# A change to a kernel

A Trainium2 kernel in raw Bass. Each change is traced through the code before it is run; then its result is given, and at the end why.

## The inputs

From the reference program:

~~~python
D_MODEL = 1024
BATCH = 1
SEQ = 256
DEPTH = 1
DEC_BATCH = 1
DEC_SEQ = 512
PAST_LEN = 128
HEAD_DIM = 64
N_ATTN_HEADS = 8
ATTN_WIDTH = N_ATTN_HEADS * HEAD_DIM
HYENA_WIDTH = D_MODEL - ATTN_WIDTH
HYENA_ORDER = 2
SHORT_CONV = 3
FILTER_EMB = 33
FILTER_BANDS = (FILTER_EMB - 1) // 2
FILTER_HIDDEN = 64
FAST_DECAY_PCT = 0.3
SLOW_DECAY_PCT = 1.5
DECAY_TARGET = 1e-2
DILATED_PATTERNS = ((128, 1), (512, 4), (2048, 16))
N_EXPERTS = 16
EC_CAPACITY = 2
D_EXPERT = 2816
NORM_EPS = 1e-6
MASK_VALUE = -1e30
IN_WIDTH = 3 * ATTN_WIDTH + 3 * HYENA_WIDTH
kernel_name = 'hymba_longnet_hyena_ec_encoder'
_drawn_inputs = setup_inputs
def setup_inputs(seed: int = 0) -> dict:
    key = jax.random.key(seed)
    ks = jax.random.split(key, 24)
    nrm = lambda k, shape, scale: jax.random.normal(k, shape, jnp.float32) * scale
    gain = lambda k, shape: 1.0 + 0.02 * jax.random.normal(k, shape, jnp.float32)
    return {
        'x_prompt': nrm(ks[0], (BATCH, SEQ, D_MODEL), 1.0),
        'x_sample': nrm(ks[1], (DEC_BATCH, DEC_SEQ, D_MODEL), 1.0),
        'norm_mix_g': gain(ks[2], (DEPTH, D_MODEL)),
        'w_in': nrm(ks[3], (DEPTH, D_MODEL, IN_WIDTH), D_MODEL ** -0.5),
        'short_w': nrm(ks[4], (DEPTH, SHORT_CONV, 3 * HYENA_WIDTH), SHORT_CONV ** -0.5),
        'short_b': nrm(ks[5], (DEPTH, 3 * HYENA_WIDTH), 0.02),
        'filt_w1': nrm(ks[6], (DEPTH, FILTER_EMB, FILTER_HIDDEN), FILTER_EMB ** -0.5),
        'filt_b1': nrm(ks[7], (DEPTH, FILTER_HIDDEN), 0.1),
        'filt_w2': nrm(ks[8], (DEPTH, FILTER_HIDDEN, FILTER_HIDDEN), FILTER_HIDDEN ** -0.5),
        'filt_b2': nrm(ks[9], (DEPTH, FILTER_HIDDEN), 0.1),
        'filt_w3': nrm(ks[10], (DEPTH, FILTER_HIDDEN, FILTER_HIDDEN), FILTER_HIDDEN ** -0.5),
        'filt_b3': nrm(ks[11], (DEPTH, FILTER_HIDDEN), 0.1),
        'filt_w4': nrm(ks[12], (DEPTH, FILTER_HIDDEN, HYENA_ORDER * 2 * HYENA_WIDTH), 0.1 * FILTER_HIDDEN ** -0.5),
        'filt_freq': gain(ks[13], (DEPTH, FILTER_HIDDEN)),
        'hyena_skip': nrm(ks[14], (DEPTH, HYENA_ORDER, HYENA_WIDTH), 1.0),
        'attn_out_g': gain(ks[15], (DEPTH, ATTN_WIDTH)),
        'hyena_out_g': gain(ks[16], (DEPTH, HYENA_WIDTH)),
        'w_out': nrm(ks[17], (DEPTH, D_MODEL, D_MODEL), D_MODEL ** -0.5),
        'norm_ffn_g': gain(ks[18], (DEPTH, D_MODEL)),
        'w_router': nrm(ks[19], (DEPTH, D_MODEL, N_EXPERTS), D_MODEL ** -0.5),
        'w_gate': nrm(ks[20], (DEPTH, N_EXPERTS, D_MODEL, D_EXPERT), D_MODEL ** -0.5),
        'w_up': nrm(ks[21], (DEPTH, N_EXPERTS, D_MODEL, D_EXPERT), D_MODEL ** -0.5),
        'w_down': nrm(ks[22], (DEPTH, N_EXPERTS, D_EXPERT, D_MODEL), D_EXPERT ** -0.5),
        'final_g': gain(ks[23], (D_MODEL,)),
    }
def setup_inputs(seed=0):
    import zlib
    import numpy as np
    out = dict(_drawn_inputs(seed))
    spreads = {}
    factors = {'filt_freq': 6.315,
     'attn_out_g': 4.315,
     'hyena_out_g': 4.484,
     'norm_ffn_g': 4.434,
     'final_g': 2.902}
    for name, (base, spread) in spreads.items():
        noise = np.random.default_rng([zlib.crc32(name.encode()), seed]).standard_normal(out[name].shape)
        drawn = base * np.exp(spread * noise) if base else spread * noise
        out[name] = jnp.asarray(drawn.astype(out[name].dtype))
    for name, factor in factors.items():
        out[name] = (out[name] * factor).astype(out[name].dtype)
    return out
~~~

## The kernel

This version passes the check below. Parts that the changes do not touch are left out, as marked.

~~~python
import math
from contextlib import ExitStack
import numpy as np
import concourse.bass as bass
from concourse import mybir
F32 = mybir.dt.float32
F32R = mybir.dt.float32r
BF16 = mybir.dt.bfloat16
U32 = mybir.dt.uint32
ALU = mybir.AluOpType
ACT = mybir.ActivationFunctionType
AX = mybir.AxisListType
P = 128
D = 1024
KD = D // P
W = 512
HEADS, DH = 8, 64
L_PROMPT, L_SAMPLE = 256, 512
TOKENS = L_PROMPT + L_SAMPLE
TILES = TOKENS // P
FIRST_TILE = (0, L_PROMPT // P)
GROUP_LEN = (L_PROMPT, L_SAMPLE)
# ... lines 23 to 25 left out
FILTER_EMB, FILTER_HID, ORDER = 33, 64, 2
EXPERTS, FF = 16, 2816
CAP_SAMPLE, CAP_PROMPT = 2 * L_SAMPLE // EXPERTS, 2 * L_PROMPT // EXPERTS
SLOTS = CAP_SAMPLE + CAP_PROMPT
BIAS_OFF = L_SAMPLE - P
BIAS_W = L_SAMPLE + BIAS_OFF
CHUNK = 2
CW = CHUNK * P
CHUNKS = FF // CW
UNITS_PER_EXPERT = 3 * CHUNKS
UNIT_W = D * CW // P
W_RAW = 4
RAW_RING, SPLIT_RING = 11, 3
# ... lines 39 to 45 left out
def unit_at(n):
    if n < 2:
        return "gu"[n], 0, 0
    m, kind = divmod(n - 2, 3)
# ... lines 50 to 52 left out
def group_of(tile):
    return 0 if tile < FIRST_TILE[1] else 1
def encoder(nc, t, out_prompt, out_sample):
    xn_dram = nc.dram_tensor("xn_rows", [TOKENS, D], F32).ap()
    y_dram = nc.dram_tensor("y_rows", [TOKENS, D], F32).ap()
    with ExitStack() as ctx:
        def sem(name):
            return ctx.enter_context(nc.semaphore(name))
        def region(name, kb, size_kb, dt=F32):
            return nc.alloc_sbuf_tensor_at(name, [P, int(size_kb * KB)], dt, offset=SBUF_BASE + int(kb * 1024))
        xreg = region("xreg", 0, 24)
        hreg = region("hreg", 24, 24)
# ... lines 65 to 79 left out
        ident = sb("ident", [P, P])
# ... lines 81 to 90 left out
        def view(reg, kb, shape, parts=P, dt=None):
            n = int(np.prod(shape))
            start = int(kb * KB)
            v = reg[0:parts, start:start + n]
            names = "abcd"[:len(shape)]
            if len(shape) == 1:
                return v
            return v.rearrange("p (" + " ".join(names) + ") -> p " + " ".join(names),
                               **{c: s for c, s in zip(names[:-1], shape[:-1])})
        x = view(xreg, 0, (TILES, D))
        x_early = view(breg, 36, (TILES, D))
        hT = view(hreg, 0, (KD, TOKENS))
# ... lines 103 to 131 left out
        kf = [view(breg, 54, (4, 1, W)), view(breg, 76, (4, 2, W))]
        uraw = [view(breg, 76 + 4 * s, (TOKENS + 4,)) for s in range(2)]
        uc = [view(breg, 84 + 4 * s, (TOKENS + 2,)) for s in range(2)]
        zsel = view(breg, 95, (2, P))
        ab = [view(hreg, 16, (2, 2, W)), view(hreg, 0, (2, 4, W))]
        ysum = [view(hreg, 16, (4, 1, W)), view(hreg, 0, (4, 2, W))]
        odd_sums = view(xreg, 16, (2, 2, W))
        uspec = view(wreg, 8, (4, W))
        w4 = view(wreg, 0, (2, ORDER, W), FILTER_HID)
        w4b_skip = view(gbc, 0, (ORDER, W), FILTER_HID + 1)
        raw = [breg[:, s * UNIT_W:(s + 1) * UNIT_W] for s in range(RAW_RING)]
        sp_unit = [[split[:, (2 * s + part) * UNIT_W:(2 * s + part + 1) * UNIT_W] for part in range(2)]
                   for s in range(SPLIT_RING)]
        def by_rows(unit, kind):
            return unit.rearrange("p (k c) -> p k c", c=(D if kind == "d" else CW))
        xg = view(xreg, 0, (D,), SLOTS)
        ysc = view(xreg, 4, (D,), SLOTS)
        xeT = [xe_split[:, part * KD * SLOTS:(part + 1) * KD * SLOTS].rearrange("p (k s) -> p k s", k=KD)
               for part in range(2)]
        hsT = [ht_split[:, part * CHUNK * SLOTS:(part + 1) * CHUNK * SLOTS].rearrange("p (j s) -> p j s", j=CHUNK)
# ... lines 152 to 164 stand in the diff
        idx_scatter = view(xreg, 22.5, (1,), SLOTS).bitcast(U32)
        gate_now = view(xreg, 22.75, (1,), SLOTS)
        yfin = view(hreg, 0, (TILES, D))
        bank = [ctx.enter_context(nc.psum_tensor(f"bank{i}", [P, 512], F32)) for i in range(8)]
        def cols(b, n, w, parts=P):
            return bank[b][0:parts, 0:n * w].rearrange("p (n w) -> p n w", n=n)
        x_in = [sem(f"x_in{i}") for i in range(TILES)]
        ident_in, consts_in, mlp_in, bias_in, gain_in = (
            sem(n) for n in ("ident_in", "consts_in", "mlp_in", "bias_in", "gain_in"))
        w_raw_in = [sem(f"w_raw_in{s}") for s in range(W_RAW)]
        w_hi, w_lo, w_out_in = sem("w_hi"), sem("w_lo"), sem("w_out_in")
        hy_in, w4_in = sem("hyena_tables_in"), sem("w4_in")
        act_step, dve_step = sem("act_step"), sem("dve_step")
        ssq_done, msq_done, root_done = sem("ssq_done"), sem("msq_done"), sem("root_done")
        mlp_mm, mlp_pre, mlp_sin = sem("mlp_mm"), sem("mlp_pre"), sem("mlp_sin")
        h_row, h_turned, h_hi, h_lo = (sem(n) for n in ("h_row", "h_turned", "h_hi", "h_lo"))
        proj_mm, proj_act, proj_dve = sem("proj_mm"), sem("proj_evac_act"), sem("proj_evac_dve")
        v_turned, vt_act, vt_dve = sem("v_turned"), sem("v_row_act"), sem("v_row_dve")
        score_mm, biased, exp_done = sem("score_mm"), sem("biased"), sem("exp_done")
        pt_mm, pt_done, pv_mm, attn_row = sem("pt_mm"), sem("pt_done"), sem("pv_mm"), sem("attn_row")
        pads = sem("pads")
        conv_mid, conv_done, u_turned = sem("conv_mid"), sem("conv_done"), sem("u_turned")
# ... lines 187 to 192 stand in the diff
        xn_row, xn_turned, xn_act, xn_dve, xn_out = (sem(n) for n in ("xn_row", "xn_turned", "xn_evac_act", "xn_evac_dve", "xn_out"))
        logit_mm, logit_off, logit_exp, aff_done = (sem(n) for n in ("logit_mm", "logit_off", "logit_exp", "aff_done"))
        affT_mm, chosen, chosen_mm, chosen_done = (sem(n) for n in ("affT_mm", "chosen", "chosen_mm", "chosen_done"))
        raw_in = [sem(f"raw_in{s}") for s in range(RAW_RING)]
        hi_done, lo_done, unit_mm = sem("hi_done"), sem("lo_done"), sem("unit_mm")
        pool_step, gathered, scattered, gate_set = (sem(n) for n in ("pool_step", "gathered", "scattered", "gate_set"))
        xe_mm, xe_hi, xe_done = sem("xe_mm"), sem("xe_hi"), sem("xe_done")
        silu_done, h_done, h_turned2 = sem("silu_done"), sem("h_done"), sem("expert_h_turned")
        hs_hi, hs_done, ysc_done = sem("hs_hi"), sem("hs_done"), sem("ysc_done")
        yfin_in = [sem(f"yfin_in{i}") for i in range(TILES)]
        fin_row, out_done = sem("fin_row"), sem("out_done")
        N_X, N_MIX, N_HY, N_FFN, N_FIN = 0, 6, 12, 18, 24
        HY = [(0, 0), (1, 0), (0, 1), (1, 1)]
        JOBS = [("A", 0, 0), ("A", 1, 0), ("A", 1, 1), ("K", 0, 0), ("U", 0, 0), ("K", 1, 0), ("K", 1, 1), ("I", 0, 0),
                ("A", 2, 0), ("U", 1, 0), ("U", 1, 1), ("K", 2, 0), ("I", 1, 0),
                ("A", 3, 0), ("A", 3, 1), ("U", 2, 0), ("K", 3, 0), ("K", 3, 1), ("I", 2, 0),
                ("U", 3, 0), ("U", 3, 1), ("I", 3, 0)]
        LAST_A = JOBS.index(("A", 3, 1)) + 1
        def through(kind, q):
            return max(n + 1 for n, job in enumerate(JOBS) if job[:2] == (kind, q))
        def half_tiles(q):
            return GROUP_LEN[HY[q][0]] // P // 2
        def ys_before(q):
            return sum(half_tiles(p) for p in range(q))
# ... lines 217 to 230 left out
        def _(sp):
# ... lines 232 to 241 left out
            sp.dma_start(ident[:, :], t["ident"]).then_inc(ident_in, 16)
# ... lines 243 to 292 left out
            sp.wait_ge(job_read, through("U", 3))
# ... lines 294 to 321 left out
            with sp.Fori(0, EXPERTS - 1) as e:
                for n in range(RAW_RING, RAW_RING + UNITS_PER_EXPERT):
                    kind, c, ahead = unit_at(n)
# ... lines 325 to 341 left out
        def _(pe):
            def filter_layer(n):
# ... lines 344 to 349 left out
                for g in range(2):
                    lo, n_pos = FIRST_TILE[g] * P, GROUP_LEN[g]
                    lhsT = mlp_w[0:FILTER_EMB, 0, :] if n == 0 else mlp_w[:, n, :]
                    rhs = (feats if n == 0 else hid)[:, lo:lo + n_pos]
                    mm = pe.matmul(bank[6 + g][0:FILTER_HID, 0:n_pos], lhsT, rhs, start=True, stop=True)
                mm.then_inc(mlp_mm, 1)
            def turn(rows, b, turned):
                for half in range(2):
                    for k in range(4):
                        mm = pe.transpose(cols(b + half, 4, P)[:, k, :], rows[half][:, k * P:(k + 1) * P], ident[:, :])
# ... lines 360 to 377 left out
            def project_prompt(r):
                for k in range(KD):
                    mm = pe.matmul(bank[2 * (r % 2) + 1][:, 0:L_PROMPT], w_raw[r % W_RAW][:, k, :], hT_prompt[:, k, :],
                                   start=(k == 0), stop=(k == KD - 1))
                mm.then_inc(proj_mm, 1)
            def turn_v(m):
# ... lines 384 to 388 left out
                for i in range(TILES):
                    mm = pe.transpose(cols(4 + 2 * (m % 2) + i // 3, 4, P)[:, i % 3, :],
                                      vT[m % 2][:, i * P:(i + 1) * P], ident[:, :])
                mm.then_inc(v_turned, 1)
            def scores(u):
                tile, head = divmod(u, HEADS)
                tok0, n_keys, _ = attn_cols(tile)
                lo = DH * (head % 2)
# ... lines 397 to 403 left out
            def turn_probs(u):
# ... lines 405 to 408 left out
                for j in range(n_keys // P):
                    mm = pe.transpose(cols(2 + u % 2, 4, P)[:, j, :], p_sb[u % 2][:, j * P:(j + 1) * P], ident[:, :])
                mm.then_inc(pt_mm, 1)
            def times_v(u):
# ... lines 413 to 417 left out
                for j in range(n_keys // P):
                    mm = pe.matmul(bank[4 + tile % 2][:, head * DH:(head + 1) * DH], pT[u % 2][:, j, :],
# ... lines 420 to 442 left out
            def turn_u(r):
# ... lines 444 to 447 left out
                for i in range(TILES):
                    mm = pe.transpose(cols(4 + 2 * (r % 2) + i // 3, 4, P)[:, i % 3, :],
                                      every_second(uc[r % 2], 2 * group_of(i), i), ident[:, :])
                    if i % 3 == 2:
                        mm.then_inc(u_turned, 1)
# ... lines 453 to 465 left out
            for n, (kind, q, at_tile) in enumerate(JOBS):
# ... lines 467 to 472 left out
                if n >= 2:
                    pe.wait_ge(job_read, n - 1)
                if kind == "A":
                    for odd in range(2):
# ... lines 477 to 482 left out
                        mm = pe.matmul(bank[b + 2 * odd + 1][:, :], h_cols, w4[:, 1, o, :], start=True, stop=True)
                if kind in "KU":
                    if kind == "K":
                        pe.wait_ge(job_read, through("A", q))
                    elif o > 0:
                        pe.wait_ge(job_read, through("I", q - 2))
                    for part in range(2):
                        table = fwd[g][:, part + (2 if kind == "K" else 0)]
                        for odd in range(2):
                            for pair in range(halves):
                                i = 2 * pair + odd
                                rhs = ab[g][:, part, i, :] if kind == "K" else uv[:, tile0 + i, :]
                                mm = pe.matmul(bank[b + 2 * part + odd][:, :],
                                               table[:, i, at_tile * P:(at_tile + 1) * P], rhs,
                                               start=(pair == 0), stop=(pair == halves - 1))
                if kind == "I":
                    for f in range(halves):
                        pe.wait_ge(y_done, ys_before(q) + f + 1)
                        for i in range(2 * halves):
                            for part in range(2):
                                mm = pe.matmul(bank[b + i][:, :], inv[g][:, part, f, i * P:(i + 1) * P],
                                               ysum[g][:, 2 * part + i % 2, f, :],
                                               start=(f == 0 and part == 0), stop=(f == halves - 1 and part == 1))
                mm.then_inc(job_mm, 1)
            def turn_four(src, b):
                for k in range(4):
                    mm = pe.transpose(cols(b, 4, P)[:, k, :], src[:, k * P:(k + 1) * P], ident[:, :])
# ... lines 510 to 520 left out
            def project_out(i):
                pe.wait_ge(mix_act, i + 1)
                pe.wait_ge(mix_dve, (i | 1) + 1)
                for half in range(2):
                    if i >= 1:
                        pe.wait_ge(res_done, 2 * i - 1 + half)
                    for k in range(KD):
                        mm = pe.matmul(bank[4 + half][:, :], hT[:, k, i * P:(i + 1) * P], wbuf[1 - half][:, k, :],
                                       start=(k == 0), stop=(k == KD - 1))
                    mm.then_inc(out_mm, 1)
            def turn_xn(i):
                pe.wait_ge(xn_row, 2 * (i + 1))
                if i >= 1:
                    pe.wait_ge(xn_act, i)
                    pe.wait_ge(xn_dve, i)
                turn([attn[:, i, :], uv[:, i, :]], 2, xn_turned)
            def logits(i):
                pe.wait_ge(consts_in, 80)
                pe.wait_ge(xn_act, i + 1)
                pe.wait_ge(xn_dve, i + 1)
                for k in range(KD):
                    mm = pe.matmul(bank[6][:, i * EXPERTS:(i + 1) * EXPERTS], hT[:, k, i * P:(i + 1) * P],
                                   wrt[:, k, :], start=(k == 0), stop=(k == KD - 1))
                mm.then_inc(logit_mm, 1)
# ... lines 545 to 550 stand in the diff
                if i + 2 < TILES:
                    turn_attn(i + 2)
                    turn_hy(i + 2)
                project_out(i)
                if i >= 1:
# ... lines 556 to 569 stand in the diff
                      start=True, stop=True).then_inc(chosen_mm, 1)
            def turn_in():
                for half in range(2):
                    for k in range(4):
                        mm = pe.transpose(cols(6 + half, 4, SLOTS)[:, k, :],
                                          xg[:, (4 * half + k) * P:(4 * half + k + 1) * P], ident[0:SLOTS, 0:SLOTS])
                    mm.then_inc(xe_mm, 1)
# ... lines 577 to 580 left out
            def multiply(n, kind, c, count):
                w_hi, w_lo = (by_rows(sp_unit[n % SPLIT_RING][part], kind) for part in range(2))
                pe.wait_ge(lo_done, count + 1)
                if kind == "d":
                    for j in range(CHUNK):
                        for half in range(2):
                            mm = three_passes(bank[4 + half][0:SLOTS, :], hsT[0][:, j, :], hsT[1][:, j, :],
                                              w_hi[:, j, half * W:(half + 1) * W], w_lo[:, j, half * W:(half + 1) * W],
                                              c == 0 and j == 0, c == CHUNKS - 1 and j == CHUNK - 1)
                else:
                    out = bank["gu".index(kind)][0:SLOTS, 0:CW]
                    for k in range(KD):
                        mm = three_passes(out, xeT[0][:, k, :], xeT[1][:, k, :], w_hi[:, k, :], w_lo[:, k, :],
                                          k == 0, k == KD - 1)
                mm.then_inc(unit_mm, 1)
            def turn_hidden(done):
                pe.wait_ge(h_done, done + 1)
                for j in range(CHUNK):
                    mm = pe.transpose(cols(2, CHUNK, SLOTS)[:, j, :], h_now[:, j * P:(j + 1) * P],
                                      ident[0:SLOTS, 0:SLOTS])
                mm.then_inc(h_turned2, 1)
# ... lines 602 to 619 left out
                    pe.wait_ge(hs_done, m)
                    d = n + 2 if more else n
                    multiply(d, "d", c, count + d)
                    if more:
                        turn_hidden(m)
            pe.sem_inc(xe_mm, 2)
# ... lines 626 to 631 stand in the diff
            with pe.Fori(0, EXPERTS - 1) as e:
                expert(e)
            expert(EXPERTS - 1, last=True)
        @block.scalar
        def _(act):
            def square_sum(src, col, junk):
                if col >= 1:
                    act.wait_ge(ssq_done, col)
                act.activation(junk, src, ACT.Square, accum_out=ssq[:, col:col + 1]).then_inc(ssq_done, 1)
# ... lines 641 to 646 left out
            def h_high(i):
                i0 = i - FIRST_TILE[1]
                if i0 < 0:
                    act.wait_ge(h_turned, 2 * i + 1)
                    act.copy(hT_prompt[:, 0:4, i * P:(i + 1) * P], cols(2 * (i % 2), 4, P)).then_inc(h_hi, 1)
                    return
                for half in range(2):
                    act.wait_ge(h_turned, 2 * i + half + 1)
                    act.copy(hT_sample[0][:, 4 * half:4 * half + 4, i0 * P:(i0 + 1) * P],
                             cols(2 * (i % 2) + half, 4, P)).then_inc(h_hi, 1)
# ... lines 657 to 671 left out
            def rows_of_v(m):
                act.wait_ge(v_turned, m + 1)
                act.copy(vrow[:, 0:3, m * P:(m + 1) * P], cols(4 + 2 * (m % 2), 4, P)[:, 0:3, :]).then_inc(vt_act, 1)
# ... lines 675 to 702 left out
            def rows_of_u(r):
# ... lines 704 to 706 left out
                act.copy(dst[:, 0:3, m * P:(m + 1) * P], cols(4 + 2 * (r % 2), 4, P)[:, 0:3, :]).then_inc(ut_act, 1)
            act.wait_ge(pads, 1)
            act.wait_ge(consts_in, 80)
            for r in range(NU):
# ... lines 711 to 713 left out
                act.copy(uraw[r % 2][:, L_PROMPT + 3:TOKENS + 3], bank[2 * (r % 2)][:, 0:L_SAMPLE]).then_inc(proj_act, 1)
# ... lines 715 to 725 left out
            def mix_columns(i):
                act.wait_ge(attn_turned, i + 1)
                act.copy(hT[:, 0:4, i * P:(i + 1) * P], cols(0, 4, P)).then_inc(mix_act, 1)
            act.wait_ge(conv_done, NU)
            for n, (kind, q, _) in enumerate(JOBS):
                if kind in "KU":
# ... lines 732 to 735 left out
                if n == JOBS.index(("U", 0, 0)):
                    for i in range(TILES):
                        square_sum(attn[:, i, :], N_MIX + i, sink)
                if n == JOBS.index(("I", 2, 0)):
                    act.wait_ge(job_read, n + 1)
                    for i in range(FIRST_TILE[1]):
                        square_sum(uv[:, i, :], N_HY + i, sink)
            take_root(7, N_MIX, TILES)
            take_root(8, N_HY, FIRST_TILE[1])
            mix_columns(0)
            mix_columns(1)
            act.wait_ge(job_read, len(JOBS))
            for i in range(FIRST_TILE[1], TILES):
                square_sum(uv[:, i, :], N_HY + i, sink)
            take_root(9, N_HY + FIRST_TILE[1], TILES - FIRST_TILE[1])
# ... lines 751 to 767 stand in the diff
                act.wait_ge(raw_in[slot], e * (16 * laps) + 16 * (turns + 1))
                if n >= SPLIT_RING:
                    done = e * UNITS_PER_EXPERT + (n - SPLIT_RING + 1)
                    act.wait_ge(unit_mm, done)
                act.copy(sp_unit[n % SPLIT_RING][0], raw[slot]).then_inc(hi_done, 1)
            def tokens_hi(count):
                for half in range(2):
                    act.wait_ge(xe_mm, count * 2 + 1 + half)
                    act.copy(xeT[0][:, 4 * half:4 * half + 4, :], cols(6 + half, 4, SLOTS)).then_inc(xe_hi, 1)
            def hidden_hi(count):
                act.wait_ge(h_turned2, count)
                act.copy(hsT[0], cols(2, CHUNK, SLOTS)).then_inc(hs_hi, 1)
            def expert(e, last=False):
                for c in range(CHUNKS):
                    m, n = e * CHUNKS + (c + 1), 2 + 3 * c
                    left = ALL_UNITS - (EXPERTS - 1) * UNITS_PER_EXPERT if last else 1 << 30
                    more = not (last and c == CHUNKS - 1)
                    for ahead in range(3):
                        if n + 3 + ahead < left:
                            hi_part(n + 3 + ahead, e)
                        if ahead == 0 and more:
                            act.wait_ge(unit_mm, e * UNITS_PER_EXPERT + (n + 1))
                            act.wait_ge(h_done, m)
                            act.activation(silu, bank[0][0:SLOTS, 0:CW], ACT.Silu).then_inc(silu_done, 1)
                        if ahead == 1 and c == CHUNKS - 2 and not last:
                            tokens_hi(e + 2)
                    if c == CHUNKS - 1:
                        act.wait_ge(unit_mm, e * UNITS_PER_EXPERT + (n + 3 if more else n + 1))
                        act.wait_ge(gate_set, e + 1)
                        act.activation(ysc[:, 0:W], bank[4][0:SLOTS, :], ACT.Copy,
                                       scale=gate_now).then_inc(ysc_done, 1)
# ... lines 799 to 810 stand in the diff
                hi_part(n, 0)
            hidden_hi(1)
            with act.Fori(0, EXPERTS - 1) as e:
                expert(e)
            expert(EXPERTS - 1, last=True)
            act.wait_ge(scattered, 16 * EXPERTS)
            act.wait_ge(gathered, 16 * (EXPERTS + 1))
            for i in range(TILES):
                act.wait_ge(yfin_in[i], 16)
                square_sum(yfin[:, i, :], N_FIN + i, xreg[:, 0:W].bitcast(BF16))
                take_root(16 + i, N_FIN + i, 1)
        @block.vector
        def _(dve):
            steps = [0]
            def step(ins):
                steps[0] += 1
                ins.then_inc(dve_step, 1)
                dve.wait_ge(dve_step, steps[0])
            def filter_arguments(n):
# ... lines 830 to 834 left out
                for g in range(2):
                    lo, n_pos = FIRST_TILE[g] * P, GROUP_LEN[g]
# ... lines 837 to 844 left out
            def mean_square(c0, count, width, n_sums):
                dve.wait_ge(ssq_done, n_sums)
                dve.tensor_scalar(msq[:, c0:c0 + count], ssq[:, c0:c0 + count], 1.0 / width, EPS,
                                  ALU.mult, ALU.add).then_inc(msq_done, 1)
# ... lines 849 to 851 left out
            def normed(dst, src, col, gain, done):
                dve.scalar_tensor_tensor(dst, src, rinv[:, col:col + 1], gain, ALU.mult, ALU.mult).then_inc(done, 1)
            def h_low_parts(i):
                i0 = i - FIRST_TILE[1]
                if i0 < 0:
                    dve.wait_ge(h_turned, 2 * i + 2)
                    dve.tensor_copy(hT_prompt[:, 4:8, i * P:(i + 1) * P],
                                    cols(2 * (i % 2) + 1, 4, P)).then_inc(h_lo, 1)
                    return
                for half in range(2):
                    dve.wait_ge(h_hi, FIRST_TILE[1] + 2 * i0 + half + 1)
                    ks, ts = slice(4 * half, 4 * half + 4), slice(i0 * P, (i0 + 1) * P)
                    ins = dve.tensor_tensor(hT_sample[1][:, ks, ts], cols(2 * (i % 2) + half, 4, P),
                                            hT_sample[0][:, ks, ts].bitcast(F32), ALU.subtract)
                ins.then_inc(h_lo, 1)
            def w_low(n):
                dve.wait_ge(w_hi, n + 1)
                dve.tensor_tensor(w_parts[n % 2][1], w_raw[n % W_RAW], w_parts[n % 2][0].bitcast(F32),
                                  ALU.subtract).then_inc(w_lo, 1)
# ... lines 871 to 882 left out
            def rows_of_v(m):
                dve.wait_ge(v_turned, m + 1)
                dve.tensor_copy(vrow[:, 3:6, m * P:(m + 1) * P],
                                cols(5 + 2 * (m % 2), 4, P)[:, 0:3, :]).then_inc(vt_dve, 1)
# ... lines 887 to 895 left out
            for r in range(R_U):
# ... lines 897 to 907 left out
                dve.tensor_scalar(dst, bank[2 * (r % 2) + 1][:, 0:L_PROMPT],
                                  -(DH ** -0.5) if r >= R_Q else 1.0, None, ALU.mult).then_inc(proj_dve, 1)
# ... lines 910 to 913 left out
            def copy_probs(u):
# ... lines 915 to 919 left out
                dve.tensor_copy(pT[u % 2][:, 0:n, :], cols(2 + u % 2, 4, P)[:, 0:n, :]).then_inc(pt_done, 1)
            def attention_row(tile):
# ... lines 922 to 925 left out
                dve.tensor_tensor(attn[:, tile, :].rearrange("p (h c) -> p h c", h=HEADS),
                                  cols(4 + tile % 2, HEADS, DH),
                                  rden[:, h0:h0 + HEADS].unsqueeze(2).to_broadcast([P, HEADS, DH]),
                                  ALU.mult).then_inc(attn_row, 1)
# ... lines 930 to 948 left out
            def rows_of_u(r):
# ... lines 950 to 952 left out
                dve.tensor_copy(dst[:, 3:6, m * P:(m + 1) * P],
                                cols(5 + 2 * (r % 2), 4, P)[:, 0:3, :]).then_inc(ut_dve, 1)
            for r in range(NU):
                dve.wait_ge(proj_mm, R_U + r + 1)
                dve.tensor_copy(uraw[r % 2][:, 1:L_PROMPT + 1],
                                bank[2 * (r % 2) + 1][:, 0:L_PROMPT]).then_inc(proj_dve, 1)
# ... lines 959 to 962 left out
                if r == NU - 2:
                    dve.wait_ge(w4_in, 48)
                    step(dve.tensor_tensor(w4[:, 1], w4[:, 0], w4b_skip[0:FILTER_HID], ALU.subtract))
                    dve.tensor_tensor(w4[:, 0], w4[:, 0], w4b_skip[0:FILTER_HID], ALU.add).then_inc(w4_done, 1)
                dve.wait_ge(conv_mid, r + 1)
                step(dve.scalar_tensor_tensor(uc[r % 2], uraw[r % 2][:, 0:TOKENS + 2], convw[:, 0, r:r + 1],
                                              uc[r % 2], ALU.mult, ALU.add))
                dve.scalar_tensor_tensor(uc[r % 2], uraw[r % 2][:, 2:TOKENS + 4], convw[:, 2, r:r + 1],
                                         uc[r % 2], ALU.mult, ALU.add).then_inc(conv_done, 1)
            def times_filter(g, f, b):
# ... lines 973 to 979 stand in the diff
                    steps[0] += 1
# ... lines 981 to 1008 stand in the diff
            for n, (kind, q, at_tile) in enumerate(JOBS):
                g, o = HY[q]
                tile0, b = FIRST_TILE[g], 4 * (n % 2)
                if n == len(JOBS) - 1:
                    mean_square(N_MIX, TILES, W, N_HY)
                    mean_square(N_HY, FIRST_TILE[1], W, N_HY + FIRST_TILE[1])
                    inverse_root(7, N_MIX, TILES)
                    dve.wait_ge(gain_in, 48)
                    for i in range(TILES):
                        normed(attn[:, i, :], attn[:, i, :], N_MIX + i, gbc[:, 0:W], attn_normed)
# ... lines 1019 to 1025 stand in the diff
                if kind in "KU":
                    dve.wait_ge(job_odd, sum(job[0] in "KU" for job in JOBS[:n + 1]))
                if kind == "A":
                    for odd in range(2):
                        for part in range(2):
                            i = 2 * at_tile + odd
                            ins = dve.tensor_tensor(ab[g][:, part, i, :], bank[b + 2 * odd + part][:, :],
                                                    decay[:, tile0 + i, :], ALU.mult)
                    ins.then_inc(job_read, 1)
                if kind == "K":
                    for part in range(2):
                        even, odd = bank[b + 2 * part][:, :], odd_sums[:, n % 2, part, :]
                        dve.tensor_tensor(kf[g][:, part, at_tile, :], even, odd, ALU.add)
                        first, second = (even, odd) if part == 0 else (odd, even)
                        ins = dve.tensor_tensor(kf[g][:, 2 + part, at_tile, :], first, second, ALU.subtract)
                    ins.then_inc(job_read, 1)
                if kind == "U":
                    dve.wait_ge(job_read, through("K", q))
                    times_filter(g, at_tile, b)
                if kind == "I":
                    for i in range(2 * half_tiles(q)):
                        ins = dve.tensor_tensor(uv[:, tile0 + i, :], bank[b + i][:, :], x12[:, o, tile0 + i, :],
                                                ALU.mult)
                    ins.then_inc(job_read, 1)
            def mix_columns(i):
                dve.wait_ge(hy_turned, i + 1)
                dst = hT[:, 4:8, (i - i % 2) * P:(i - i % 2 + 2) * P].rearrange("p k (c o) -> p k c o", o=2)
                dve.tensor_copy(dst[:, :, :, i % 2], cols(1, 4, P)).then_inc(mix_dve, 1)
            mix_columns(0)
            mean_square(N_HY + FIRST_TILE[1], TILES - FIRST_TILE[1], W, N_FFN)
            mix_columns(1)
            inverse_root(9, N_HY + FIRST_TILE[1], TILES - FIRST_TILE[1])
            for i in range(FIRST_TILE[1], TILES):
                normed(uv[:, i, :], uv[:, i, :], N_HY + i, gbc[:, W:D], hy_normed)
# ... lines 1060 to 1068 stand in the diff
                    dve.tensor_tensor(x[:, i, half * W:(half + 1) * W], x[:, i, half * W:(half + 1) * W],
                                      bank[4 + half][:, :], ALU.add).then_inc(res_done, 1)
                if i >= 1:
                    xn_columns(i - 1)
                mean_square(N_FFN + i, 1, D, N_FFN + i + 1)
                inverse_root(10 + i, N_FFN + i, 1)
                if i == 0:
                    dve.wait_ge(gain_in, 64)
# ... lines 1077 to 1103 stand in the diff
            dve.tensor_copy(idxT[:, 0:EXPERTS], bank[2][0:SLOTS, 0:EXPERTS])
            dve.tensor_copy(idxT[:, EXPERTS:EXPERTS + 1], bank[2][0:SLOTS, EXPERTS - 1:EXPERTS])
            dve.tensor_copy(gateT, bank[3][0:SLOTS, 0:EXPERTS]).then_inc(chosen_done, 1)
            def lo_part(n, e):
                dve.wait_ge(hi_done, e * UNITS_PER_EXPERT + (n + 1))
                s = n % SPLIT_RING
                dve.tensor_tensor(sp_unit[s][1], raw[n % RAW_RING], sp_unit[s][0].bitcast(F32),
                                  ALU.subtract).then_inc(lo_done, 1)
            def hidden():
                dve.tensor_tensor(h_now, bank[1][0:SLOTS, 0:CW], silu, ALU.mult).then_inc(h_done, 1)
            def tokens_lo(count):
                dve.wait_ge(xe_hi, count * 2)
                for half in range(2):
                    ks = slice(4 * half, 4 * half + 4)
                    ins = dve.tensor_tensor(xeT[1][:, ks, :], cols(6 + half, 4, SLOTS), xeT[0][:, ks, :].bitcast(F32),
                                            ALU.subtract)
                ins.then_inc(xe_done, 1)
            def hidden_lo(count):
                dve.wait_ge(hs_hi, count)
                dve.tensor_tensor(hsT[1], cols(2, CHUNK, SLOTS), hsT[0].bitcast(F32),
                                  ALU.subtract).then_inc(hs_done, 1)
            def expert(e, last=False):
                for c in range(CHUNKS):
                    m, n = e * CHUNKS + (c + 1), 2 + 3 * c
                    left = ALL_UNITS - (EXPERTS - 1) * UNITS_PER_EXPERT if last else 1 << 30
                    more = not (last and c == CHUNKS - 1)
                    for ahead in range(3):
                        if n + 3 + ahead < left:
                            lo_part(n + 3 + ahead, e)
# ... lines 1133 to 1138 left out
                            tokens_lo(e + 2)
                    if c == CHUNKS - 1:
                        dve.wait_ge(unit_mm, e * UNITS_PER_EXPERT + (n + 3 if more else n + 1))
                        dve.wait_ge(gate_set, e + 1)
                        dve.tensor_scalar(ysc[:, W:D], bank[5][0:SLOTS, :], gate_now, None,
                                          ALU.mult).then_inc(ysc_done, 1)
# ... lines 1145 to 1152 stand in the diff
            for n in (3, 4):
                lo_part(n, 0)
            hidden_lo(1)
            with dve.Fori(0, EXPERTS - 1) as e:
                expert(e)
            expert(EXPERTS - 1, last=True)
            dve.wait_ge(gain_in, 80)
            for i in range(TILES):
                mean_square(N_FIN + i, 1, D, N_FIN + i + 1)
                inverse_root(16 + i, N_FIN + i, 1)
# ... lines 1163 to 1168 stand in the diff
                pool.wait_ge(index_set, count)
                pool.indirect_dma_start(xg, None, xn_dram, bass.IndirectOffsetOnAxis(ap=idx_gather, axis=0),
                                        bounds_check=last_row).then_inc(gathered, 16)
            pool.wait_ge(chosen_done, 1)
            pool.tensor_copy(idx_gather, idxT[:, 0:1]).then_inc(pool_step, 2)
            gather(pool_step, 2)
            with pool.Fori(0, EXPERTS) as e:
# ... lines 1176 to 1183 left out
                pool.indirect_dma_start(y_dram, bass.IndirectOffsetOnAxis(ap=idx_scatter, axis=0), ysc, None,
                                        bounds_check=last_row, compute_op=ALU.add).then_inc(scattered, 16)
                pool.wait_ge(scattered, e * 16 + 16)
            pool.wait_ge(gathered, 16 * (EXPERTS + 1))
def shape_tables():
    f32 = np.float32
    tables = {"ident": np.eye(P, dtype=f32)}
# ... lines 1191 to 1233 left out
~~~

## The check

Each version is built for the chip and then run in the instruction-level simulator with its race detector on. The run must end, and the outputs must be finite and agree with the reference within bounds. A version can fail by a data race, a semaphore race, a deadlock, NaN or inf, wrong values, a read of memory that it has not written, or a refusal by the build. The simulator fills memory that was never written with NaN and refuses most reads of bytes that still belong to an earlier tile. The race detector takes semaphore waits and drains, with what follows from them, as order. Queue order serves between TensorE's matmuls and transposes, except in the row-tile case below; on another engine it does not order a compute instruction's write after an earlier compute instruction's read, whatever the distance. It also counts as data races, when nothing orders them, two engines on one PSUM bank and 32-partition quadrant, reads included; two matmuls from different row tiles of one tiling mode into one bank and quadrant; and two Pool instructions in which different Q7 cores both read or both write the same 16 partitions, the cores being counted from each operand's start partition. A wait on an engine's compute instruction covers its earlier compute instructions. Most reads of SBUF or PSUM bytes last written under another tensor's name are refused, padding included.

## Change 1, to the kernel above

~~~diff
--- before.py
+++ after.py
@@ -152,13 +152,15 @@
                for part in range(2)]
         h_now = view(xreg, 16, (CW,), SLOTS)
         silu = view(xreg, 17, (CW,), SLOTS)
-        affT = view(xreg, 16, (TOKENS,), EXPERTS)
-        lmax = view(xreg, 19, (TILES,))
-        lsum = view(xreg, 19.125, (TILES,))
-        aff = view(xreg, 19.5, (TILES, EXPERTS))
-        vals = view(xreg, 20, (SLOTS,), EXPERTS)
-        idxf = view(xreg, 20.5, (SLOTS,), EXPERTS)
-        idxu = view(xreg, 21, (SLOTS,), EXPERTS).bitcast(U32)
+        S_TILES = TILES - FIRST_TILE[1]
+        affT = [hreg[0:EXPERTS, 0:L_PROMPT], view(xreg, 16, (L_SAMPLE,), EXPERTS)]
+        lmax = [hreg[:, 2 * TOKENS:2 * TOKENS + 2], view(xreg, 19, (S_TILES,))]
+        lsum = [hreg[:, 2 * TOKENS + 2:2 * TOKENS + 4], view(xreg, 19.125, (S_TILES,))]
+        aff = [hreg[:, 2 * TOKENS + 4:2 * TOKENS + 4 + 2 * EXPERTS].rearrange("p (i e) -> p i e", e=EXPERTS),
+               view(xreg, 19.5, (S_TILES, EXPERTS))]
+        vals, idxu = (hreg[0:EXPERTS, TOKENS + n * SLOTS:TOKENS + (n + 1) * SLOTS] for n in range(2))
+        idxu = idxu.bitcast(U32)
+        idxf = hreg[0:EXPERTS, 3 * TOKENS:3 * TOKENS + SLOTS]
         idxT = view(xreg, 21.5, (EXPERTS + 1,), SLOTS).bitcast(U32)
         gateT = view(xreg, 22, (EXPERTS,), SLOTS)
         idx_gather = view(xreg, 22.25, (1,), SLOTS).bitcast(U32)
@@ -187,6 +189,7 @@
         ut_act, ut_dve = sem("u_row_act"), sem("u_row_dve")
         w4_done = sem("w4_done")
         job_mm, job_odd, job_read, y_done = sem("job_mm"), sem("job_odd_sums"), sem("job_read"), sem("y_done")
+        mirror_read, mirror_step = sem("mirror_read"), sem("mirror_step")
         attn_normed, attn_turned, mix_act = sem("attn_normed"), sem("attn_turned"), sem("mix_evac_act")
         hy_normed, hy_turned, mix_dve = sem("hy_normed"), sem("hy_turned"), sem("mix_evac_dve")
         out_mm, res_done, y_init = sem("out_mm"), sem("residual_done"), sem("y_init")
@@ -545,6 +548,12 @@
             for i in range(2):
                 turn_attn(i)
                 turn_hy(i)
+            def turn_affinities(g):
+                pe.wait_ge(aff_done, g + 1)
+                for i in range(GROUP_LEN[g] // P):
+                    mm = pe.matmul(bank[(7, 0)[g]][0:EXPERTS, i * P:(i + 1) * P], aff[g][:, i, :], ident[:, :],
+                                   start=True, stop=True)
+                mm.then_inc(affT_mm, 1)
             pe.wait_ge(job_read, len(JOBS))
             pe.wait_ge(w_out_in, 32)
             for i in range(TILES):
@@ -556,14 +565,12 @@
                     turn_xn(i - 1)
                 if i >= 2:
                     logits(i - 2)
+                if i == TILES - 2:
+                    turn_affinities(0)
             logits(TILES - 2)
             turn_xn(TILES - 1)
             logits(TILES - 1)
-            pe.wait_ge(aff_done, 1)
-            for i in range(TILES):
-                b, col = (1, i * P) if i < FIRST_TILE[1] else (0, (i - FIRST_TILE[1]) * P)
-                mm = pe.matmul(bank[b][0:EXPERTS, col:col + P], aff[:, i, :], ident[:, :], start=True, stop=True)
-            mm.then_inc(affT_mm, 1)
+            turn_affinities(1)
             pe.wait_ge(chosen, 1)
             pe.matmul(bank[2][0:SLOTS, 0:EXPERTS], idxf, ident[0:EXPERTS, 0:EXPERTS], start=True, stop=True)
             pe.matmul(bank[3][0:SLOTS, 0:EXPERTS], vals, ident[0:EXPERTS, 0:EXPERTS],
@@ -626,6 +633,7 @@
             pe.wait_ge(gathered, 16)
             turn_in()
             pe.wait_ge(xe_done, 1)
+            pe.wait_ge(lo_done, SPLIT_RING)
             multiply(0, "g", 0, 0)
             multiply(1, "u", 0, 1)
             turn_hidden(0)
@@ -751,17 +759,21 @@
             def xn_columns(i):
                 act.wait_ge(xn_turned, 2 * i + 1)
                 act.copy(hT[:, 0:4, i * P:(i + 1) * P], cols(2, 4, P)).then_inc(xn_act, 1)
+            def router_exp(g):
+                act.wait_ge(logit_off, g + 1)
+                act.activation(aff[g], aff[g], ACT.Exp).then_inc(logit_exp, 1)
             for i in range(TILES):
                 if i + 2 < TILES:
                     mix_columns(i + 2)
+                if i == TILES - 2:
+                    router_exp(0)
                 act.wait_ge(res_done, 2 * (i + 1))
                 square_sum(x[:, i, :], N_FFN + i, attn[:, i, :].bitcast(BF16))
                 take_root(10 + i, N_FFN + i, 1)
                 if i >= 1:
                     xn_columns(i - 1)
             xn_columns(TILES - 1)
-            act.wait_ge(logit_off, 1)
-            act.activation(aff, aff, ACT.Exp).then_inc(logit_exp, 1)
+            router_exp(1)
             def hi_part(n, e):
                 slot, turns = n % RAW_RING, n // RAW_RING
                 laps = UNITS_PER_EXPERT // RAW_RING
@@ -799,12 +811,12 @@
                     if more:
                         hidden_hi(m + 1)
             act.sem_inc(ysc_done, 2)
-            act.wait_ge(chosen_done, 1)
             act.wait_ge(xn_out, 32 * TILES)
             act.wait_ge(out_mm, 2 * TILES)
+            for n in range(SPLIT_RING):
+                hi_part(n, 0)
+            act.wait_ge(chosen_done, 1)
             tokens_hi(1)
-            for n in range(3):
-                hi_part(n, 0)
             act.wait_ge(unit_mm, 1)
             act.activation(silu, bank[0][0:SLOTS, 0:CW], ACT.Silu).then_inc(silu_done, 1)
             for n in (3, 4):
@@ -973,7 +985,7 @@
                 kc, ks, kmc, kms = (kf[g][:, m, f, :] for m in range(4))
                 y = [ysum[g][:, m, f, :] for m in range(4)]
                 uc_, us, umc, ums = (uspec[:, m, :] for m in range(4))
-                first = steps[0]
+                first, done = steps[0], ys_before(q) + f
                 def op(dst, a, b_, alu, after=None):
                     if after is not None:
                         dve.wait_ge(dve_step, first + after)
@@ -981,28 +993,27 @@
                     return dve.tensor_tensor(dst, a, b_, alu).then_inc(dve_step, 1)
                 ce, se = bank[b][:, :], bank[b + 2][:, :]
                 co, so = odd_sums[:, n % 2, 0, :], odd_sums[:, n % 2, 1, :]
-                if ys_before(q) + f > 0:
-                    dve.wait_ge(y_done, ys_before(q) + f)
+                if done > 0:
+                    dve.wait_ge(y_done, done)
                 op(uc_, ce, co, ALU.add)
                 op(us, se, so, ALU.add)
                 op(umc, se, so, ALU.subtract)
                 dve.tensor_tensor(ums, ce, co, ALU.subtract).then_inc(job_read, 1)
                 op(y[0], uc_, kc, ALU.mult, after=1)
                 op(y[1], us, ks, ALU.mult, after=2)
-                op(y[2], umc, kms, ALU.mult, after=3)
-                dve.wait_ge(job_read, n + 1)
-                op(y[3], ums, kmc, ALU.mult)
+                dve.wait_ge(dve_step, first + 3)
+                dve.tensor_tensor(y[2], umc, kms, ALU.mult).then_inc(mirror_read, 1)
                 op(y[0], y[0], y[1], ALU.subtract, after=5)
-                op(y[2], y[2], y[3], ALU.add, after=7)
-                op(y[1], uc_, ks, ALU.mult, after=8)
-                op(y[3], umc, kmc, ALU.mult, after=9)
-                op(uc_, us, kc, ALU.mult, after=10)
-                op(umc, ums, kms, ALU.mult, after=11)
-                op(uc_, y[1], uc_, ALU.add, after=12)
-                op(umc, y[3], umc, ALU.subtract, after=13)
-                op(y[1], y[0], y[2], ALU.subtract, after=14)
-                op(y[3], uc_, umc, ALU.subtract, after=15)
-                op(y[0], y[0], y[2], ALU.add, after=16)
+                dve.wait_ge(mirror_step, 4 * done + 1)
+                dve.wait_ge(mirror_read, done + 1)
+                op(y[2], y[2], y[3], ALU.add)
+                op(y[1], uc_, ks, ALU.mult, after=6)
+                op(uc_, us, kc, ALU.mult, after=8)
+                op(uc_, y[1], uc_, ALU.add, after=9)
+                op(y[1], y[0], y[2], ALU.subtract, after=10)
+                dve.wait_ge(mirror_step, 4 * done + 4)
+                op(y[3], uc_, umc, ALU.subtract)
+                op(y[0], y[0], y[2], ALU.add, after=11)
                 dve.wait_ge(dve_step, steps[0])
                 dve.tensor_tensor(y[2], uc_, umc, ALU.add).then_inc(y_done, 1)
             dve.wait_ge(hy_in, 16 * 13)
@@ -1019,7 +1030,7 @@
                     inverse_root(8, N_HY, FIRST_TILE[1])
                     for i in range(FIRST_TILE[1]):
                         normed(uv[:, i, :], uv[:, i, :], N_HY + i, gbc[:, W:D], hy_normed)
-                if n == 1:
+                if n == 0:
                     rows_of_u(NU - 1)
                     dve.wait_ge(conv_done, NU)
                 dve.wait_ge(job_mm, n + 1)
@@ -1060,9 +1071,35 @@
             def xn_columns(i):
                 dve.wait_ge(xn_turned, 2 * i + 2)
                 dve.tensor_copy(hT[:, 4:8, i * P:(i + 1) * P], cols(3, 4, P)).then_inc(xn_dve, 1)
+            def softmax(g):
+                n, first = GROUP_LEN[g] // P, FIRST_TILE[g]
+                dve.wait_ge(logit_mm, first + n)
+                logit = cols(6, TILES, EXPERTS)[:, first:first + n, :]
+                step(dve.tensor_reduce(lmax[g], logit, AX.X, ALU.max))
+                dve.tensor_tensor(aff[g], logit, lmax[g].unsqueeze(2).to_broadcast([P, n, EXPERTS]),
+                                  ALU.subtract).then_inc(logit_off, 1)
+                dve.wait_ge(logit_exp, g + 1)
+                step(dve.tensor_reduce(lsum[g], aff[g], AX.X, ALU.add))
+                step(dve.reciprocal(lmax[g], lsum[g]))
+                dve.tensor_tensor(aff[g], aff[g], lmax[g].unsqueeze(2).to_broadcast([P, n, EXPERTS]),
+                                  ALU.mult).then_inc(aff_done, 1)
+            def choose(g):
+                dve.wait_ge(affT_mm, g + 1)
+                step(dve.tensor_copy(affT[g], bank[(7, 0)[g]][0:EXPERTS, 0:GROUP_LEN[g]]))
+                first, cap = ((CAP_SAMPLE, CAP_PROMPT), (0, CAP_SAMPLE))[g]
+                for n in range(first, first + cap, 8):
+                    step(dve.max(vals[:, n:n + 8], affT[g]))
+                    step(dve.max_index(idxu[:, n:n + 8], vals[:, n:n + 8], affT[g]))
+                    if n + 8 < first + cap:
+                        step(dve.match_replace(affT[g], vals[:, n:n + 8], affT[g], -1.0))
             for i in range(TILES):
                 if i + 2 < TILES:
                     mix_columns(i + 2)
+                if i == TILES - 2:
+                    softmax(0)
+                if i == TILES - 1:
+                    choose(0)
+                    dve.tensor_copy(idxf[:, CAP_SAMPLE:SLOTS], idxu[:, CAP_SAMPLE:SLOTS])
                 dve.wait_ge(x_in[i], 32)
                 for half in range(2):
                     dve.wait_ge(out_mm, 2 * i + half + 1)
@@ -1077,27 +1114,9 @@
                 normed(attn[:, i, :], x[:, i, 0:W], N_FFN + i, gbc[:, 0:W], xn_row)
                 normed(uv[:, i, :], x[:, i, W:D], N_FFN + i, gbc[:, W:D], xn_row)
             xn_columns(TILES - 1)
-            dve.wait_ge(logit_mm, TILES)
             dve.wait_ge(y_init, 16 * TILES)
-            logit = cols(6, TILES, EXPERTS)
-            step(dve.tensor_reduce(lmax, logit, AX.X, ALU.max))
-            dve.tensor_tensor(aff, logit, lmax.unsqueeze(2).to_broadcast([P, TILES, EXPERTS]),
-                              ALU.subtract).then_inc(logit_off, 1)
-            dve.wait_ge(logit_exp, 1)
-            step(dve.tensor_reduce(lsum, aff, AX.X, ALU.add))
-            step(dve.reciprocal(lmax, lsum))
-            dve.tensor_tensor(aff, aff, lmax.unsqueeze(2).to_broadcast([P, TILES, EXPERTS]),
-                              ALU.mult).then_inc(aff_done, 1)
-            dve.wait_ge(affT_mm, 1)
-            dve.tensor_copy(affT[:, 0:L_SAMPLE], bank[0][0:EXPERTS, 0:L_SAMPLE])
-            step(dve.tensor_copy(affT[:, L_SAMPLE:TOKENS], bank[1][0:EXPERTS, 0:L_PROMPT]))
-            for lo, hi, slot0, cap in ((0, L_SAMPLE, 0, CAP_SAMPLE), (L_SAMPLE, TOKENS, CAP_SAMPLE, CAP_PROMPT)):
-                for n in range(slot0, slot0 + cap, 8):
-                    step(dve.max(vals[:, n:n + 8], affT[:, lo:hi]))
-                    step(dve.max_index(idxu[:, n:n + 8], vals[:, n:n + 8], affT[:, lo:hi]))
-                    if n + 8 < slot0 + cap:
-                        step(dve.match_replace(affT[:, lo:hi], vals[:, n:n + 8], affT[:, lo:hi], -1.0))
-            dve.tensor_copy(idxf[:, CAP_SAMPLE:SLOTS], idxu[:, CAP_SAMPLE:SLOTS])
+            softmax(1)
+            choose(1)
             dve.tensor_scalar(idxf[:, 0:CAP_SAMPLE], idxu[:, 0:CAP_SAMPLE], float(L_PROMPT), None,
                               ALU.add).then_inc(chosen, 1)
             dve.wait_ge(chosen_mm, 1)
@@ -1145,8 +1164,6 @@
                     if more:
                         hidden_lo(m + 1)
             tokens_lo(1)
-            for n in range(3):
-                lo_part(n, 0)
             dve.wait_ge(unit_mm, 2)
             dve.wait_ge(silu_done, 1)
             hidden()
@@ -1163,6 +1180,23 @@
                 normed(yfin[:, i, :], yfin[:, i, :], N_FIN + i, gbc[:, :], fin_row)
         @block.gpsimd
         def _(pool):
+            for n, (kind, q, f) in enumerate(JOBS):
+                if kind != "U":
+                    continue
+                g, done = HY[q][0], ys_before(q) + f
+                kmc, kms, y3 = kf[g][:, 2, f, :], kf[g][:, 3, f, :], ysum[g][:, 3, f, :]
+                umc, ums = uspec[:, 2, :], uspec[:, 3, :]
+                pool.wait_ge(job_read, n + 1)
+                pool.tensor_tensor(y3, ums, kmc, ALU.mult).then_inc(mirror_step, 1)
+                pool.wait_ge(mirror_step, 4 * done + 1)
+                pool.tensor_tensor(ums, ums, kms, ALU.mult).then_inc(mirror_step, 1)
+                pool.wait_ge(mirror_read, done + 1)
+                pool.tensor_tensor(umc, umc, kmc, ALU.mult).then_inc(mirror_step, 1)
+                pool.wait_ge(mirror_step, 4 * done + 3)
+                pool.tensor_tensor(umc, umc, ums, ALU.subtract).then_inc(mirror_step, 1)
+            for n in range(SPLIT_RING):
+                pool.wait_ge(hi_done, n + 1)
+                pool.tensor_tensor(sp_unit[n][1], raw[n], sp_unit[n][0].bitcast(F32), ALU.subtract).then_inc(lo_done, 1)
             last_row = pool.to_reg(TOKENS - 1)
             def gather(index_set, count):
                 pool.wait_ge(xn_out, 32 * TILES)
~~~

### Trace

1. The hunks in order.
   - View hunk: `affT`, `lmax`, `lsum` and `aff` become pairs. The prompt half lies in `hreg`, the sample half in `xreg` at 16 to 19.75 KiB. `vals`, `idxu` and `idxf` move to `hreg`.
   - Semaphores: `mirror_read` and `mirror_step` are new.
   - PE: `turn_affinities(g)` uses bank 7 or bank 0, and the call for g=0 stands inside the loop at i=4. `lo_done` >= 3 is awaited before the first `multiply`.
   - ACT: `router_exp(0)` runs at i=4. Three `hi_part` calls move ahead of `chosen_done`.
   - DVE: `times_filter` gives four operations to Pool. `rows_of_u(NU - 1)` moves from n==1 to n==0. `softmax(0)` runs at i=4 and `choose(0)` at i=5. Three `lo_part` calls are removed.
   - Pool: the mirror products are added, then three low-part subtractions.

2. Which bytes of `hreg` do the new views take? `hT` is `(KD, TOKENS)` = 8 x 768 floats, the whole 24 KiB. `affT[0]` is floats 0 to 255, which is k=0, token columns 0 to 255. SLOTS = 64+32 = 96, so `vals` and `idxu` are 768 to 959, which is k=1, columns 0 to 191. `lmax`, `lsum` and `aff` are 1536 to 1571, which is k=2, columns 0 to 35. `idxf` is 2304 to 2399, which is k=3, columns 0 to 95. All lie in tiles 0 and 1. `project_out(0..1)` and `logits(0..1)` read those columns earlier on the PE. `softmax(0)` opens with `dve.wait_ge(logit_mm, first + n)` = 2, which covers `logits(1)` and the PE reads before it. The ACT and DVE writes of those columns precede through `xn_act` and `xn_dve`, which `logits` awaits. The overlay is ordered.

3. Are the sample views safe in `xreg`? `x` fills 24 KiB, and 16 KiB onward is tile 4. `dve.wait_ge(y_init, 16 * TILES)` still stands before `softmax(1)`, so the store of `x` is done first. The ACT reads of `x` were awaited through `ssq_done` in `mean_square`. Closed by those two waits.

4. Can the early softmax deadlock? DVE at i=4 awaits `logit_mm` >= 2. PE i=3 reaches `logits(1)` after `project_out(3)`, whose highest wait is `res_done` 6 (DVE i=2), and `turn_xn(2)`, which needs `xn_row` 6 (DVE i=2). ACT at i=4 awaits `logit_off` 1, which `softmax(0)` gives; DVE then awaits `logit_exp` 1. `choose(0)` at DVE i=5 awaits `affT_mm` 1, sent at PE i=4 after `aff_done` 1. No cycle shows.

5. Does `softmax(0)` have bank 6 to itself? All logits go to one bank: `bank[6][:, i * EXPERTS:(i + 1) * EXPERTS]`. Two DVE instructions read it, the `tensor_reduce` on `logit` and the subtraction, at DVE i=4 once `logit_mm` is 2. At PE i=4 the queue is `project_out(4)`, `turn_xn(3)`, `logits(2)`, `turn_affinities(0)`. So `logits(2)` stands before the first PE wait on `aff_done`.

6. What holds `logits(2)` back? `project_out(4)` awaits `mix_act` 5, `mix_dve` (4|1)+1 = 6 and `res_done` 7 and 8. `mix_columns(5)` runs at DVE i=3, and so does the addition that makes `res_done` 8. `turn_xn(3)` awaits `xn_row` 8 (the `normed` pair of DVE i=3), `xn_act` 3 and `xn_dve` 3. `logits(2)` awaits `xn_act` 3 and `xn_dve` 3, both from `xn_columns(2)` at i=3. Every DVE count is met before `softmax(0)` issues its first bank 6 read.

7. Is there an order the other way, from `logits(2)` to the reads? The DVE wait is 2, while `logits(2)` makes `logit_mm` 3. ACT adds none: its part at i=4 only follows `logit_off`. Thus the matmuls of tile 2 write bank 6, columns 32 to 47, all four quadrants, while DVE may read columns 0 to 31 of that bank. Disjoint columns do not help: the Trainium skill's PSUM page states that a TensorE write and a VectorE read collide on a bank and quadrant whatever the address. This is an unordered pair on one bank. The timing is close too: the last `normed` at i=3 releases both `turn_xn(3)` and the DVE step into `softmax(0)`.

8. Is bank 7 clear for `turn_affinities(0)`? Job 21 has b=4 and reads banks 4 to 7; PE awaits `job_read` = `len(JOBS)`. Later `turn_in` writes banks 6 and 7 after `gathered`, which follows `chosen_done`. Bank 0 for g=1 was last read by ACT in `mix_columns(5)`, whose `mix_act` 6 `project_out(5)` awaits. Nothing wrong here.

9. Are the Pool products ordered? For `done`=0, Pool awaits `job_read` n+1, which the DVE `ums` instruction raises after the other three sums. `y3` is written, then `ums` is overwritten after `mirror_step` 1, `umc` after `mirror_read` 1 (DVE's read), and the last subtraction waits for 3. DVE reads `y[3]` after `mirror_step` 1 and `umc` after 4. For `done`=5 the counts are 21, 23 and 24, and six U jobs give 24. Operands are SBUF, all 128 partitions, so each Q7 core stays on its own 16. The DVE `after` indices: 5 is `y[1]`, 6 the first `y[0]` subtraction, 8 `y[1]`, 9 `uc_`, 10 the `uc_` sum, 11 the next `y[1]`. They match the new numbering.

10. Does `lo_done` mix two engines' increments? Pool gives 1 to 3. DVE's first `lo_part(3)` awaits `hi_done` 4, which ACT sends after `unit_mm` 1, which PE reaches only after `lo_done` 3. The sources do not overlap. What else shares the `split` memory is in lines left out.

11. `rows_of_u(NU - 1)` at n==0 relies on `u_turned` waits in lines left out; it still precedes DVE's handling of every job.

12. Weighing: steps 5 to 7 give a PSUM bank 6 conflict between `logits(2)` on PE and the two `softmax(0)` reads on DVE, unordered in both directions on printed lines. No other fault stands. The forecast is that the race detector reports a data race on bank 6.

Verdict before the run: it fails with a data race (chance of passing: 5 in 100).

### Result

The version failed with a data race.

~~~text
PsumBankConflict: PSUM bank conflict (core 0): PE WRITE(bank6) and the earlier DVE READ(bank6) both use PSUM bank 6, partitions 0-31, and nothing orders them: the earlier instruction is DVE instruction #511 and engine PE is only synchronized with DVE instructions through #509.
Prior Instruction I-6307 : DVE TensorTensor wait:S[dve_step]>=126 out=[dt.float32@hreg_50_set+1540:[[6144, 128], [1, 32]]] in=[dt.float32@bank6_set:[[512, 128], [1, 32]], dt.float32@hreg_50_set+1536:[[6144, 128], [1, 2], [0, 16]]] op=AluOpType.subtract  update:S[logit_off]++1
Current Instruction I-2561 :  PE Matmult wait:S[xn_evac_dve]>=3 out=[dt.float32@bank6_set+32:[[512, 128], [1, 16]]] in=[dt.float32@wrt_70_set:[[128, 128], [1, 16]], dt.float32@hreg_50_set+256:[[6144, 128], [1, 128]]] start_tensor_calc=True stop_tensor_calc=False tile_size=(128, 128) tile_position=(0, 0) 
~~~

## Trying a fix

Step 7 found it. I-6307 is the subtraction in `softmax(0)` (DVE #511, reading bank 6 columns 0 to 31); I-2561 is the first matmul of `logits(2)`, writing from column 32. PE must wait for `logit_off` 1, which that last bank 6 read raises.

~~~diff
--- before.py
+++ after.py
@@ -539,4 +539,6 @@
                 turn([attn[:, i, :], uv[:, i, :]], 2, xn_turned)
             def logits(i):
+                if i == FIRST_TILE[1]:
+                    pe.wait_ge(logit_off, 1)
                 pe.wait_ge(consts_in, 80)
                 pe.wait_ge(xn_act, i + 1)
~~~

`logit_off` 1 covers the subtraction and the earlier `tensor_reduce`, so both reads precede `logits(2)` and everything later on PE. No cycle arises: `softmax(0)` needs only `logit_mm` 2, from `logits(1)` in the preceding PE iteration. The second `logit_off` follows `logit_mm` 6, hence follows this wait. The remaining risk is a hidden fault in memory whose placement is left out, such as `split`, written earlier by the moved `hi_part` calls. Chance of passing: 85 in 100.

The patched version passed the check.

The pass confirms that ordering the two bank 6 reads before `logits(2)` removes the reported race; the patched version was not run on a chip. This is a cure; the split softmax stays. The same wait could stand at the call in trip i=4. "Needs only `logit_mm` 2" holds for the reads: `softmax(0)` also has `dve.wait_ge(logit_exp, g + 1)`. The `split` risk was a guess at left-out lines.

## Why change 1 failed

The rule that decides, which the Trainium skill's PSUM page gives too, is that two engines on one bank and quadrant need an order, disjoint columns included. Before the change the one softmax awaited `logit_mm` >= `TILES`, so every logits matmul preceded the reads. The page measured such a pair: error 1004, and colliding readers mostly got wrong data. A run on a chip would be harmed whenever the two overlap; not run there.

The trace in hindsight. The forecast was right. Step 7 decided it, on the counts of steps 5 and 6.

The +1540 offset in `hreg` agrees with step 2's layout. The patched version keeps the `hreg` overlay, the Pool products and the moved low parts, and its pass settles those doubts for the simulator. Steps 10 and 11 left the sharing of `split` and the `u_turned` waits to left-out lines. In step 11 only the new place precedes every job; at n==1 the call came after DVE's handling of job 0. No second fault was named.

To carry over. When another engine's reads of a PSUM bank are moved ahead of some of the matmuls into that bank, check that those matmuls and the reads are ordered, or use another bank or another 32-partition quadrant; disjoint columns do not separate them.
